# A change to a kernel

A Trainium2 kernel in Tile. Each change is traced through the code before it is run; then its result is given, and at the end why.

## The inputs

From the reference program:

~~~python
D_MODEL = 2048
BATCH = 1
SEQ = 256
DEPTH = 2
MIX_WIDTH = D_MODEL
HY_WIDTH = MIX_WIDTH // 2
HY_ORDER = 2
HY_DIRS = 2
HY_EMB = 33
HY_BANDS = (HY_EMB - 1) // 2
HY_FFN = 64
HY_RATE_MIN = 3.07
HY_RATE_MAX = 15.35
SHORT_CONV = 3
GLA_WIDTH = MIX_WIDTH - HY_WIDTH
GLA_HEADS = 4
GLA_DK = GLA_WIDTH // (2 * GLA_HEADS)
GLA_DV = GLA_WIDTH // GLA_HEADS
GLA_RANK = 16
GLA_TAU = 16.0
GLA_CHUNK = 64
RW_HEAD = 64
RW_HEADS = D_MODEL // RW_HEAD
RW_DECAY_LORA = 96
RW_ICLR_LORA = 96
RW_GATE_LORA = 256
RW_LOG_DECAY_MAX = 0.606531
RW_GN_EPS = 64e-5
D_FF = 4 * D_MODEL
NORM_EPS = 1e-6
N_EVEN = (DEPTH + 1) // 2
N_ODD = DEPTH // 2
PROJ_SPLITS = (3 * HY_WIDTH, GLA_HEADS * GLA_DK, GLA_HEADS * GLA_DK, GLA_WIDTH, GLA_WIDTH, GLA_RANK, GLA_RANK)
IN_WIDTH = sum(PROJ_SPLITS)
kernel_name = 'hybrid_hyena_gla_rwkv7_encoder'
_first_inputs = setup_inputs
~~~

The reference program's inputs, by name, type and shape:

~~~text
x: float32 [1, 256, 2048]
c: float32 [1, 2048]
mix_norm_g: float32 [1, 2048]
mix_ada_w: float32 [1, 2048, 6144]
mix_ada_b: float32 [1, 6144]
ab_w_in: float32 [1, 2048, 6176]
ab_w_out: float32 [1, 2048, 2048]
hy_conv_w: float32 [1, 3, 3072]
hy_conv_b: float32 [1, 3072]
hy_ffn_w1: float32 [1, 33, 64]
hy_ffn_b1: float32 [1, 64]
hy_freq1: float32 [1, 64]
hy_ffn_w2: float32 [1, 64, 64]
hy_ffn_b2: float32 [1, 64]
hy_freq2: float32 [1, 64]
hy_ffn_w3: float32 [1, 64, 4096]
hy_decay: float32 [1, 4096]
hy_skip: float32 [1, 2, 1024]
gla_up: float32 [1, 2, 16, 512]
gla_up_b: float32 [1, 2, 512]
gla_norm_g: float32 [1, 1024]
tm_norm_g: float32 [1, 2048]
tm_ada_w: float32 [1, 2048, 6144]
tm_ada_b: float32 [1, 6144]
rw_mu: float32 [1, 6, 2048]
rw_w_r: float32 [1, 2048, 2048]
rw_w_k: float32 [1, 2048, 2048]
rw_w_v: float32 [1, 2048, 2048]
rw_w0: float32 [1, 2, 2048]
rw_w1: float32 [1, 2, 2048, 96]
rw_w2: float32 [1, 2, 96, 2048]
rw_a0: float32 [1, 2, 2048]
rw_a1: float32 [1, 2, 2048, 96]
rw_a2: float32 [1, 2, 96, 2048]
rw_g1: float32 [1, 2048, 256]
rw_g2: float32 [1, 256, 2048]
rw_k_k: float32 [1, 2048]
rw_k_a: float32 [1, 2048]
rw_r_k: float32 [1, 32, 64]
rw_gn_g: float32 [1, 2048]
rw_gn_b: float32 [1, 2048]
rw_w_o: float32 [1, 2048, 2048]
ffn_norm_g: float32 [2, 2048]
ffn_ada_w: float32 [2, 2048, 6144]
ffn_ada_b: float32 [2, 6144]
ffn_w1: float32 [2, 2048, 8192]
ffn_w2: float32 [2, 8192, 2048]
final_norm_g: float32 [2048]
~~~

## The kernel

This version passes the check below. Parts that the changes do not touch are left out, as marked.

~~~python
# ... lines 1 to 5 stand in the diff
F32 = mybir.dt.float32
F32R = mybir.dt.float32r
AF = mybir.ActivationFunctionType
ALU = mybir.AluOpType
AX = mybir.AxisListType
PSUM = bass.MemoryType.PSUM
P = 128
T = 256
D = 2048
KT = D // P
NB = 512
KG = 4
FF = 8192
EPS = 1e-6
SUBS = ("mix", "f0", "tm", "f1")
# ... lines 21 to 27 stand in the diff
def _cols(v):
    return np.asarray(v).reshape(-1, P).T
class _Pack:
    def __init__(self):
        self.parts, self.at, self.n = [], {}, 0
    def add(self, name, a):
        full = np.zeros((P, a.shape[1]), np.float32)
        full[: a.shape[0]] = a
        self.parts.append(full)
        self.at[name] = (self.n, a.shape[1])
# ... lines 38 to 40 left out
def _hyena_constants():
# ... lines 42 to 47 left out
    kim = f[:, T : T + P].copy()
    kre = f[:, :P].copy()
# ... lines 50 to 54 left out
    tiles = lambda a: np.concatenate(np.split(a, a.shape[0] // P, axis=0), axis=1).astype(np.float32)
# ... lines 56 to 63 left out
    same = (i[:, None] // c) == (i[None, :] // c)
# ... lines 65 to 75 left out
def _rwkv_constants():
    o = {}
    for d in range(2):
        st = _block_tri(64, True, d == 1)
# ... lines 80 to 92 left out
def layout(i):
    a = {}
    a["x"] = np.asarray(i["x"])[0]
    rows = lambda w: np.asarray(w).T.reshape(3 * KT, P, 2, D // 2)
# ... lines 97 to 175 left out
    a["fg"] = np.asarray(i["final_norm_g"]).reshape(1, D)
    a = {k: np.ascontiguousarray(v, dtype=v.dtype) for k, v in a.items()}
    return a, {**pk.at, "hc": hk.at, "rc": rk.at, "rc1": rk1.at}
class Build:
    def __init__(self, ctx, tc, A, out, at, stages=None, dbg=None):
        self.ctx, self.tc, self.nc, self.A, self.out, self.at = ctx, tc, tc.nc, A, out, at
        self.stages = stages or SUBS + ("final",)
        self.dbg = dbg or {}
        self.n = 0
        self.label = "io"
    def name(self, s="t"):
        self.n += 1
        return f"{self.label}_{s}_{self.n}"
    def t(self, pool, shape, tag, bufs=None, dt=F32):
        return pool.tile(list(shape), dt, name=self.name(tag), tag=tag, bufs=bufs)
    def pool(self, ctx, name, bufs=1, **kw):
        return ctx.enter_context(self.tc.tile_pool(name=name, bufs=bufs, **kw))
    def dump(self, key, ap):
        if key in self.dbg:
            self.nc.sync.dma_start(self.dbg[key], ap)
    def run(self):
        nc, ctx, A = self.nc, self.ctx, self.A
        self.const = self.pool(ctx, "const")
        self.wp = self.pool(ctx, "wp", bufs=3)
# ... lines 200 to 205 stand in the diff
        self.ps = self.pool(ctx, "ps", bufs=4, space=PSUM)
        npv = A["pv"].shape[1]
        self.pv = self.t(self.const, [P, npv], "pv")
        nc.sync.dma_start(self.pv, A["pv"])
        self.xstack = ctx.enter_context(ExitStack())
        self.ones = self.t(self.const, [P, P], "ones")
        nc.vector.memset(self.ones, 1.0)
        self.ident = self.v("ident")
        self.s = self.t(self.const, [P, D], "s")
        nc.sync.dma_start(self.s, A["c"].partition_broadcast(P))
        for b in range(4):
            u, sb = self.t(self.tmp, [P, NB], "u"), self.s[:, b * NB : (b + 1) * NB]
            nc.scalar.activation(u, sb, AF.Tanh, scale=0.5)
            nc.vector.tensor_scalar(u, u, 0.5, 0.5, ALU.mult, ALU.add)
            nc.vector.tensor_tensor(sb, sb, u, ALU.mult)
        self.ada_left = {(s, i): KT for s in self.stages if s in SUBS for i in range(3)}
        self.ada_next, self.ada_sum, self.ada_out, self.ada_done = [], {}, {}, {}
        self.label = self.stages[0]
        if self.stages[0] != "mix":
            self.load_x()
        for s in SUBS:
            if s in self.stages:
                self.label = s
                self.rate = RATE[s]
                if s[0] == "f":
                    self.ffn(s)
                elif s == "mix":
                    self.mix()
                else:
                    self.rwkv()
        self.final()
    def load_x(self):
        self.open_x(self.A["x"].rearrange("(j p) d -> p j d", p=P))
        self.ssq = self.t(self.small, [P, 2, 4], "ssq")
# ... lines 240 to 251 stand in the diff
    def ada_load(self):
        left, s = self.ada_left, self.label
        todo = [(s, 2)] if not left.get((s, 0)) and not left.get((s, 1)) else []
        if s == "mix" and left.get((s, 0)) != left.get((s, 1)):
            todo = [(s, 1)]
        todo += [(q, i) for q in SUBS for i in range(2)]
        for u in todo:
            if left.get(u):
                w = self.t(self.wp, [P, 2, D // 2], "w")
                i = KT - left[u]
                self.nc.sync.dma_start(w, self.A["ada_" + u[0]][u[1] * KT + i])
                left[u] -= 1
                return [*u, i, w, 0]
    def bg(self, n=1):
        for _ in range(n):
            while len(self.ada_next) < 2:
                u = self.ada_load()
                if u is None:
                    break
                self.ada_next.append(u)
# ... lines 272 to 279 left out
    def bg_gen(self, n):
        for _ in range(n):
            if self.bg():
                yield 1
    def need(self, s, third, i=KT - 1):
        while self.ada_done.get((s, third), -1) < i:
            assert self.bg()
        return self.ada_out[(s, third)]
    def ada_half(self, s, third, i, w, j):
        nc, V = self.nc, self.nc.vector
        u = (s, third)
        if i == 0 and j == 0:
            self.ada_sum[u] = self.t(self.small, [P, 2, KT], "as", bufs=4)
            self.ada_out[u] = self.t(self.small, [P, KT], f"ss{third}")
        a, r = self.ada_sum[u], self.ada_out[u]
        V.scalar_tensor_tensor(w[:, j], w[:, j], 1.0, self.s[:, j * (D // 2) : (j + 1) * (D // 2)], ALU.mult, ALU.mult, accum_out=a[:, j, i : i + 1])
        group = 2 if s == "mix" and third < 2 else 4
        if j == 0 or (i + 1) % group:
            return
        c = slice(i + 1 - group, i + 1)
        V.tensor_tensor(r[:, c], a[:, 0, c], a[:, 1, c], ALU.add)
        V.tensor_tensor(r[:, c], r[:, c], self.v(f"ab_{s}")[:, third * KT :][:, c], ALU.add)
# ... lines 302 to 316 stand in the diff
    def rstd(self, total, n, eps, shape):
        nc = self.nc
        v = self.t(self.small, shape, "rv")
        nc.vector.tensor_scalar(v, total, 1.0 / n, eps, ALU.mult, ALU.add)
# ... lines 321 to 329 left out
    def row_rstd(self):
        nc = self.nc
        tot = self.t(self.small, [P, 2], "tot")
        nc.vector.tensor_reduce(tot, self.ssq, AX.X, ALU.add)
        return self.rstd(tot, D, EPS, [P, 2])
    def norm_t(self, s, split=True):
        h, step = self.norm_steps(s, split)
        for k2 in range(KT // 2):
            step(k2)
        return (lambda k: [a[:, k % 8, :] for a in h[k // 8]]) if split else h
    def norm_steps(self, s, split=True):
        nc = self.nc
        r = self.row_rstd()
        dg = self.t(self.small, [P, 2, P], "dg", bufs=1)
        for j in range(2):
            nc.vector.tensor_scalar(dg[:, j, :], self.ident, r[:, j : j + 1], None, ALU.mult)
        if split:
            h = [[self.t(self.hp, [P, KT // 2, T], "h", dt=F32R) for _ in range(2)] for _ in range(2)]
# ... lines 348 to 373 left out
    def split(self, a, hi, lo, eng=None):
        self.nc.scalar.copy(hi, a)
        (eng or self.nc.vector).tensor_tensor(lo, a, hi, ALU.subtract)
    def parts(self, w, nj=2):
        n = w.shape[1]
        for i in range(0, n, n // 2):
            a = w[:, i : i + n // 2]
            wh, wl = [self.t(self.ws, [P, n // 2, w.shape[2]], t, dt=F32R) for t in ("wh", "wl")]
# ... lines 382 to 384 left out
    def load(self, name, n, g, pools):
        p = pools[self.n % len(pools)]
        w = self.t(p, [P, KG, NB], "w")
        self.nc.sync.dma_start(w, self.A[name][n, g])
        self.due += self.rate
        while self.due >= 1.0:
            self.due -= 1.0
            self.bg()
        return w
    def prod(self, out, l, r, start, stop):
        mm = self.nc.tensor.matmul
        mm(out, lhsT=l[0], rhs=r[0], start=start, stop=False)
        mm(out, lhsT=l[0], rhs=r[1], start=False, stop=False)
        mm(out, lhsT=l[1], rhs=r[0], start=False, stop=stop)
    def feat_tiles(self, pt, k0, w, act):
        for j, wh, wl in w:
            k = k0 + j
            for q in range(4):
                c = slice(q * P, (q + 1) * P)
                self.prod(pt[q // 2][:, q % 2, :], (wh[:, c], wl[:, c]), act(k), k == 0 and q % 2 == 0, k == KT - 1 and q % 2 == 1)
    def feat_block(self, name, n, act, pools):
        pt = [self.t(self.mm, [P, 2, T], "mm") for _ in range(2)]
        for g in range(KT // KG):
            self.feat_tiles(pt, g * KG, self.parts(self.load(name, n, g, pools)), act)
        return pt
    def tok_block(self, name, n, ks, act, pools, pt=None):
        pt = pt or [self.t(self.mm, [P, NB], "mm") for _ in range(2)]
        for g in range(ks[0] // KG, ks[1] // KG):
            w = self.load(name, n, g, pools)
            for j, wh, wl in self.parts(w):
                k = g * KG + j
                hi, lo = act(k)
                for m in range(2):
                    c = slice(m * P, (m + 1) * P)
                    self.prod(pt[m], (hi[:, c], lo[:, c]), (wh, wl), k == ks[0], k == ks[1] - 1)
# ... lines 420 to 432 stand in the diff
    def hc(self, name):
        o, n = self.at["hc"][name]
        return self.hcv[:, o : o + n]
    def sine(self, ps, b, f):
        nc = self.nc
        pool = self.tmp
        y = self.t(pool, [64, T], "u")
        nc.vector.tensor_scalar(y, ps, self.hc(b)[:64], self.hc(f)[:64], ALU.add, ALU.mult)
# ... lines 441 to 452 left out
    def filters(self, bp, spec):
        nc, A = self.nc, self.A
        ps = self.t(self.ps, [64, T], "ps")
        nc.tensor.matmul(ps, lhsT=self.hc("hy_w1")[:33], rhs=self.hc("zT")[:33], start=True, stop=True)
        f = self.sine(ps, "hy_ffn_b1", "hy_freq1")
        ps = self.t(self.ps, [64, T], "ps")
        nc.tensor.matmul(ps, lhsT=self.hc("hy_w2")[:64], rhs=f, start=True, stop=True)
        f = self.sine(ps, "hy_ffn_b2", "hy_freq2")
        F, Fi, Fa = self.hc("F"), self.hc("Fim0"), self.hc("Fa0")
        yield 1
        for o in range(2):
            fil = []
            for d in range(2):
# ... lines 466 to 472 left out
                for tt in range(2):
                    q = self.t(bp, [P, 1024], "b")
                    nc.scalar.activation(q, dk, AF.Exp, scale=self.hc("nt")[:, tt : tt + 1])
                    for b in range(2):
                        sl = slice(b * NB, (b + 1) * NB)
# ... lines 478 to 495 left out
            for b in range(2):
                sl = slice(b * NB, (b + 1) * NB)
# ... lines 498 to 510 left out
    def spectral(self, bp, src, k, cb):
        nc = self.nc
        F = self.hc("F")
        sl = slice(cb * NB, (cb + 1) * NB)
# ... lines 515 to 533 left out
    def short_conv(self, bp, pt, n):
        nc = self.nc
        u = self.t(bp, [P, 4, T], "b")
        for q in range(4):
            c = n * 4 + q
            w = [self.v(f"cw{j}")[:, c : c + 1] for j in range(3)]
            src = pt[q // 2][:, q % 2, :]
# ... lines 541 to 557 left out
    def hyena(self, bp, yp, spec, lhs, cb, first):
# ... lines 559 to 561 left out
        k0 = self.spectrum(spec, 0)
# ... lines 563 to 581 left out
    def gla(self, bp, yp, lhs):
        nc, A = self.nc, self.A
# ... lines 584 to 589 left out
        for k, wh, wl in self.parts(wlr):
# ... lines 591 to 645 left out
        for tt in range(2):
            aa = [att[:, tt, :], self.t(self.tmp, [P, NB], "u")]
            for d in range(2):
                pt = self.t(self.ps, [P, H, P], "ps")
                for h in range(H):
                    sl = slice(tt * P, (tt + 1) * P)
# ... lines 652 to 654 left out
        S = {}
        for step in range(3):
            for d in range(2):
                c = step if d == 0 else 3 - step
                nxt = c + 1 if d == 0 else c - 1
                rows = slice((c % 2) * 64, (c % 2) * 64 + 64)
# ... lines 661 to 679 left out
        for tt in range(2):
# ... lines 681 to 700 left out
            for h in range(H):
                sl = slice(h * T, (h + 1) * T)
# ... lines 703 to 713 left out
    def mix(self):
        nc = self.nc
        with ExitStack() as st:
            self.lp = self.pool(st, "lp")
            bp = self.pool(st, "bp", bufs=13, reuse_waits="tile")
# ... lines 719 to 730 left out
            for k2 in range(KT // 2):
                ws = {}
# ... lines 733 to 747 left out
            yp = self.pool(st, "yp", bufs=4, reuse_waits="tile")
            y = [self.hyena(bp, yp, spec, lhs, cb, first) for cb in range(2)]
            y += self.gla(bp, yp, lhs)
            yh = [[self.t(self.hp, [P, KT // 2, T], "h", dt=F32R) for _ in range(2)] for _ in range(2)]
            for i in range(4):
                if "y" in self.dbg:
                    nc.sync.dma_start(self.dbg["y"][:, 4 * i : 4 * i + 4, :], y[i])
                for q in range(0, 4, 2):
                    c = slice(i % 2 * 4 + q, i % 2 * 4 + q + 2)
                    self.split(y[i][:, q : q + 2, :], *(a[:, c, :] for a in yh[i // 2]))
            yl = lambda k: [a[:, k % 8, :] for a in yh[k // 8]]
        self.open_x(self.A["x"].rearrange("(j p) d -> p j d", p=P))
        for n in range(4):
            pt = self.tok_block("w_out", n, (0, KT), yl, [self.wp])
            self.residual("mix", n, pt)
# ... lines 763 to 767 left out
    def pt(self, shape):
        if self.npt is not None:
            self.npt += 1
        return self.t(self.ps, shape, "ps") if self.npt is None or self.npt % 2 else self.t(self.mm, shape, "mm")
    def weave(self, *streams):
        live = [[0.0, *g] if len(g) == 3 else [0.0, *g, 0] for g in streams if g[0] is not None]
        while live:
            s = min(live, key=lambda s: (s[0] + 0.5) / s[2])
            s[0] += 1
            if s[3]:
                with self.tc.high_priority(s[3]):
                    done = next(s[1], None) is None
            else:
# ... lines 781 to 786 stand in the diff
                yield 1
    def inv_sqrt(self, v, pool, tag, bufs=None):
        nc = self.nc
        r, q = (self.t(pool, list(v.shape), tag, bufs=bufs) for _ in range(2))
        nc.scalar.activation(r, v, AF.Ln)
        nc.scalar.activation(r, r, AF.Exp, scale=-0.5)
        nc.vector.scalar_tensor_tensor(q, r, -0.5, r, ALU.mult, ALU.mult)
        nc.vector.tensor_tensor(q, q, v, ALU.mult)
# ... lines 795 to 803 stand in the diff
        def ahead(i):
# ... lines 805 to 815 stand in the diff
        for i in range(tiles // 2):
            x, v = nxt
            if 2 * i + 2 < tiles:
                nxt = ahead(i + 1)
            for k in range(2):
                yield 2 * i + k, [a[:, k, :] for a in x], [a[:, k, :] for a in v]
    def rwkv_linear(self, name, n, j, out):
        steps = self.stream(name, n, self.xd[j], KT)
        yield next(steps)
        pt = [self.t(self.mm, [P, 2, T], "mm") for _ in range(2)]
# ... lines 826 to 832 stand in the diff
            self.nc.scalar.copy(out[:, 2 * q : 2 * q + 2, :], pt[q])
        yield 1
    def in_turn(self, gens, lead):
        for i, g in enumerate(gens):
            n = 18 if i == 0 else 17
            for j in range(n):
                if j == n - lead and i + 1 < len(gens):
                    next(gens[i + 1])
# ... lines 841 to 857 stand in the diff
        self.ab = [tc.dram_tile([P, 2304], F32, name=f"ab{p}") for p in range(16)]
# ... lines 859 to 865 stand in the diff
            self.pc = self.t(kp, [P, 16, 2, 4], "pc")
            self.ksc = self.t(kp, [P, 2, KT], "ksc")
            nc.vector.tensor_scalar(self.ksc[:, 0, :], self.v("ka"), 0.5, None, ALU.mult)
            nc.vector.tensor_scalar(self.ksc[:, 1, :], self.v("ka"), -0.5, 1.0, ALU.mult, ALU.add)
            vp = self.pool(st, "vp", reuse_waits="tile")
            vt = {}
            def values(n, pool):
                def tiles():
                    vt[n] = self.t(pool, [P, 4, T], "v")
# ... lines 875 to 881 stand in the diff
                self.rcv[n] = self.t(pool, [P, A[n].shape[1]], n)
                nc.scalar.dma_start(self.rcv[n], A[n])
            self.hw = self.t(rk, [97, 2, T], "hw")
            self.ha = self.t(rk, [97, 2, T], "ha")
            kr = {}
            def keys(n):
                k, r = (self.t(rk, [P, 4, T], t, bufs=2) for t in ("k", "r"))
                kr[n] = [r, k]
                yield from self.rwkv_linear("rw_k", n, 2, lambda: k)
                kr[n] += self.norm_keys(rk, n, k)
            mains = [g for n in range(4) for g in (keys(n), self.rwkv_linear("rw_r", n, 0, lambda n=n: kr[n][0]))]
            mains = self.in_turn(mains + [values(0, vp)], LD)
            with ExitStack() as st2:
                self.hp = self.pool(st2, "hp", bufs=4, reuse_waits="tile")
                h, norm = self.norm_steps("tm", False)
                xx = [self.t(self.hp, [P, 8, T], "h") for _ in range(2)]
# ... lines 898 to 904 left out
                nc.scalar.dma_start(xs, self.x)
                self.xstack.close()
                self.rate = 0.0
                mixes = self.spill_mixes(h, xx)
# ... lines 909 to 915 stand in the diff
                    r, k, kk, kh = kr[n]
                    up = [None, None]
                    def lane(o):
                        for i in range(2):
                            p = 4 * n + 2 * i + o
                            if o == 0:
                                up[i] = self.t(p1, [97, 4, T], "up", bufs=2)
                                nc.sync.dma_start(up[i], A["rw_up"][p // 2])
                            c = p % 4
                            yield from self.rwkv_keys(p1, p, r[:, c, :], k[:, c, :], kk[:, c, :], kh[:, c, :], up[i][:, :, o * P : (o + 1) * P])
                    def late():
                        for _ in range(3):
                            yield 1
# ... lines 929 to 951 stand in the diff
                    if p < 15:
# ... lines 953 to 995 stand in the diff
                u = self.t(self.tmp, [P, 2, T], "u")
                for q in range(2):
                    self.mixed(h, xx, j, k + q, u[:, q, :])
                self.nc.sync.dma_start(self.xd[j][:, k : k + 2, :], u)
                yield 1
    def lora(self, h, xx):
        nc, A = self.nc, self.A
        acc = [self.t(self.ps, [P, 2, T], "ps") for _ in range(3)]
        for k in range(KT):
            if k % 2 == 0:
                w = self.t(self.wp, [P, 2, 640], "w")
                nc.sync.dma_start(w, A["rw_lo"][k // 2])
            for n, j in enumerate((1, 4, 5)):
                m = 96 if n < 2 else P
                z = self.t(self.tmp, [P, T], "u")
                self.mixed(h, xx, j, k, z)
                for d in range(2):
                    c0 = n * 192 + d * m
                    nc.tensor.matmul(acc[n][:m, d, :], lhsT=w[:, k % 2, c0 : c0 + m], rhs=z, start=k == 0 and d == 0, stop=k == KT - 1 and d == 1)
# ... lines 1015 to 1019 left out
        nc.scalar.copy(ha[:96], acc[1][:96])
        nc.scalar.activation(hg, acc[2], AF.Tanh, scale=0.5)
        nc.gpsimd.tensor_scalar(hg, hg, 0.5, 0.5, ALU.mult, ALU.add)
    def norm_keys(self, rp, n, k):
        nc = self.nc
        V = nc.vector
        col = lambda i: self.v("kk")[:, 4 * n + i : 4 * n + i + 1]
        ss = self.t(rp, [P, 4, T], "kk", bufs=2)
# ... lines 1028 to 1040 left out
    def rwkv_keys(self, rp, p, r, k, kk, kh, up):
        nc, A = self.nc, self.A
        V, Gp, S, PE = nc.vector, nc.gpsimd, nc.scalar, nc.tensor
# ... lines 1044 to 1050 left out
        for d in range(2):
# ... lines 1052 to 1087 left out
            pts = []
# ... lines 1089 to 1104 left out
        pt = self.pt([P, T])
        PE.matmul(pt, lhsT=self.rc("bo"), rhs=kr, start=True, stop=True)
# ... lines 1107 to 1110 left out
    def invert(self, b):
        nc, V = self.nc, self.nc.vector
        nd = self.nd[b]
        e = self.t(self.ep, [P, 32, 32], "E")
        for d in range(2):
            for quad in range(4):
                src = bass.AP(tensor=nd.tensor, offset=nd.offset + 32 * quad * 2048 + 1024 * d + 32 * (quad % 2), ap=[[64, 16], [2048, 32], [1, 32]])
# ... lines 1118 to 1130 left out
        for d in range(2):
            ps = slice(64 * d, 64 * d + 64)
# ... lines 1133 to 1136 left out
    def pair_load(self, rp, p):
# ... lines 1138 to 1150 left out
        for quad in range(4):
            rows, h = slice(32 * quad, 32 * quad + 32), quad % 2
# ... lines 1153 to 1157 left out
    def pair_prep(self, rp, z, v):
        nc = self.nc
        V, Gp, S, PE = nc.vector, nc.gpsimd, nc.scalar, nc.tensor
        halves = (slice(0, 64), slice(64, 128))
        c4 = lambda ap: ap.rearrange("p (c t) -> p c t", t=64)
        X, Tt, N = z["X"], z["T"], z["N"]
        z["v"] = v
        z["S"], z["Q"], z["BKT"], z["M"] = ([None] * 4, [None] * 4), [], [], []
        vp = self.pt([P, 4, P])
# ... lines 1167 to 1170 left out
        for d in range(2):
            Q = self.t(rp, [P, 4, 2, 64], "Q", bufs=6)
# ... lines 1173 to 1200 left out
        for d in range(2):
# ... lines 1202 to 1208 left out
            for cc in range(2):
                r1 = slice(64 * cc, 64 * cc + 32)
                V.tensor_scalar(y[r1], pt[r1], -1.0, None, ALU.mult)
            yield 1
            pt = self.pt([P, 4, 32])
            for n in range(4):
                for cc in range(2):
                    r1, r2 = slice(64 * cc, 64 * cc + 32), slice(64 * cc + 32, 64 * cc + 64)
                    if d == 0:
                        PE.matmul(pt[r1, n, :], lhsT=Tt[r1, n, :], rhs=y[r1, n, :], start=True, stop=True, tile_position=(64 * cc, 64 * cc))
                    else:
                        PE.matmul(pt[r2, n, :], lhsT=y[r1, n, :], rhs=X[r1, 4 + n, :32], start=True, stop=True, tile_position=(64 * cc, 64 * cc + 32))
            for cc in range(2):
                rr = slice(64 * cc + 32 * d, 64 * cc + 32 * d + 32)
                S.copy(X[rr, 4 * d : 4 * d + 4, 32 * (1 - d) : 32 * (1 - d) + 32], pt[rr])
            yield 1
    def pair_chain(self, rp, z):
        nc = self.nc
        V, Gp, S, PE = nc.vector, nc.gpsimd, nc.scalar, nc.tensor
        halves = (slice(0, 64), slice(64, 128))
        X, p = z["X"], z["p"]
        z["r"] = self.t(rp, [P, 2, T], "r", bufs=2)
        nc.sync.dma_start(z["r"], self.ab[p][:, :2048].rearrange("p (d n) -> p d n", d=2)[:, :, T : 2 * T])
        z["bon"] = self.t(rp, [P, T], "bon", bufs=4)
        nc.sync.dma_start(z["bon"], self.ab[p][:, 2048:])
        z["g2"] = self.t(rp, [P, 2, P], "g2", bufs=3)
        nc.sync.dma_start(z["g2"], self.A["rw_g2"][p // 4][:, :, p % 4 * P : p % 4 * P + P])
        st = [None, None]
        for step in range(4):
            cs = (step, 3 - step)
            r0 = []
            for d, c in enumerate(cs):
# ... lines 1241 to 1258 stand in the diff
            for d, c in enumerate(cs):
                Q, pc = z["Q"][d], self.pc[:, p, d, :]
# ... lines 1261 to 1267 stand in the diff
                else:
                    V.scalar_tensor_tensor(new, pt, pc[:, c : c + 1], st[d], ALU.mult, ALU.add)
                S.copy(Q[:64, nx, 0, :], new[:64])
                V.tensor_copy(Q[64:, nx, 1, :], new[64:])
                z["S"][d][nx] = new
# ... lines 1273 to 1278 stand in the diff
            pt = self.pt([P, T])
            for step in range(4):
                c = step if d == 0 else 3 - step
                cs = slice(c * 64, c * 64 + 64)
                for hd in range(2):
                    hs = halves[hd]
                    if step:
                        PE.matmul(pt[hs, cs], lhsT=z["S"][d][c][hs, :], rhs=z["r"][hs, d, cs], start=True, stop=False)
                    PE.matmul(pt[hs, cs], lhsT=z["Q"][d][:, c, hd, :], rhs=z["M"][d][:, hd, c, 64:], start=step == 0, stop=True)
            if d == 0:
                S.copy(o, pt)
            else:
                V.tensor_tensor(o, o, pt, ALU.add)
            yield 1
    def pair_tail(self, rp, z, yd):
        nc = self.nc
        V, Gp, S, PE = nc.vector, nc.gpsimd, nc.scalar, nc.tensor
        p, o, bon = z["p"], z["o"], z["bon"]
        col = lambda n: self.v(n)[:, p : p + 1]
        pt = self.pt([P, T])
        PE.matmul(pt, lhsT=self.rc("bo"), rhs=o, start=True, stop=True)
        Gp.tensor_tensor(bon, bon, z["v"], ALU.mult)
        yield 1
        V.scalar_tensor_tensor(o, pt, -1.0 / 64.0, o, ALU.mult, ALU.add)
        sq = self.t(rp, [P, T], "gn", bufs=4)
        S.activation(sq, o, AF.Square)
        yield 1
        pt = self.pt([P, T])
        PE.matmul(pt, lhsT=self.rc("bo"), rhs=sq, start=True, stop=True)
        yield 1
        va = self.t(rp, [P, T], "gn", bufs=4)
        V.tensor_scalar(va, pt, 1.0 / 64.0, 64e-5, ALU.mult, ALU.add)
        rs, q = self.inv_sqrt(va, rp, "gn", 4)
        yield 1
        V.scalar_tensor_tensor(rs, q, 1.5, rs, ALU.add, ALU.mult)
        V.tensor_tensor(o, o, rs, ALU.mult)
        S.activation(o, o, AF.Identity, scale=col("rw_gn_g"), bias=col("rw_gn_b"))
        yield 1
        Gp.tensor_tensor(o, o, bon, ALU.add)
        pt = self.pt([P, T])
        for j in range(2):
# ... lines 1320 to 1326 stand in the diff
        with ExitStack() as st:
            hid_p = self.pool(st, "hid", bufs=8, reuse_waits="tile")
            wx = self.pool(st, "wx", bufs=2, reuse_waits="tile")
            pools = [self.wp, wx]
            h = self.norm_t(s)
            for half in range(2):
                hid = []
                for n in range(8):
                    if n % 2 == 0:
                        hid.append([self.t(hid_p, [P, 8, T], "hid", dt=F32R) for _ in range(2)])
                    pt = self.feat_block(f"w1_{l}", 8 * half + n, h, pools)
                    for q in range(2):
                        u = self.t(self.tmp, [P, 2, T], "u")
                        nc.scalar.activation(u, pt[q], AF.Relu)
                        nc.vector.tensor_tensor(u, u, u, ALU.mult)
                        c = slice((n % 2) * 4 + 2 * q, (n % 2) * 4 + 2 * q + 2)
                        self.split(u, *(a[:, c, :] for a in hid[-1]), nc.gpsimd)
                act = lambda k: [a[:, k % 8, :] for a in hid[k // 8 - 4 * half]]
                for n in range(D // NB):
                    pt = self.tok_block(f"w2_{l}", n, (32 * half, 32 * half + 32), act, pools)
                    self.residual(s, n, pt, half == 1)
    def final(self):
        self.label = "fin"
        nc = self.nc
        if "final" not in self.stages:
# ... lines 1352 to 1358 stand in the diff
            for b in range(4):
                sl = slice(b * NB, (b + 1) * NB)
                nc.vector.scalar_tensor_tensor(self.x[:, j, sl], self.x[:, j, sl], r[:, j : j + 1], fg[:, sl], ALU.mult, ALU.mult)
            nc.sync.dma_start(ov[:, j, :], self.x[:, j, :])
def kernel(**inputs):
    import concourse.bacc as bacc
    import concourse.tile as tile
    from concourse.bass_utils import run_bass_kernel_spmd
    arrays, at = layout(inputs)
    nc = bacc.Bacc("TRN2", target_bir_lowering=False, num_devices=1)
    A = {n: nc.dram_tensor(f"in_{n}", a.shape, mybir.dt.from_np(a.dtype), kind="ExternalInput").ap() for n, a in arrays.items()}
    out = nc.dram_tensor("out", (T, D), F32, kind="ExternalOutput").ap()
    with tile.TileContext(nc) as tc, ExitStack() as ctx:
        Build(ctx, tc, A, out, at).run()
    r = run_bass_kernel_spmd(nc, [{f"in_{n}": a for n, a in arrays.items()}], core_ids=[0])
    return r.results[0]["out"].reshape(1, T, D)
~~~

## The check

Each version is built for the chip and then run in the instruction-level simulator with its race detector on. The run must end, and the outputs must be finite and agree with the reference within bounds. A version can fail by a data race, a semaphore race, a deadlock, NaN or inf, wrong values, a read of memory that it has not written, or a refusal by the build. The simulator fills memory that was never written with NaN and refuses most reads of bytes that still belong to an earlier tile. Tile gives a tile its slot at its first write; tiles of one tag take their slots in the order in which the code first writes them, while other ready work may be reordered; a deadlock over slots is found when the kernel is built.

## Change 1, to the kernel above

~~~diff
--- before.py
+++ after.py
@@ -1,5 +1,5 @@
 import math
-from contextlib import ExitStack
+from contextlib import ExitStack, nullcontext
 import numpy as np
 import concourse.bass as bass
 from concourse import mybir
@@ -21,7 +21,10 @@
 FX, FN, NU, XD = 4, 2, 1, 4
 RATE = {"mix": 1.8, "f0": 1.3, "tm": 0.8, "f1": 0.8}
 HA, HB, HN, HT = 1000, 1000, 0, 0
-BG, IV, CH, MT, B0, M0, M1, WO, LD = 3, 12, 7, 6, 2, 4, 4, 15, 4
+LG, MK, GBF, XS = 2, 7, 1, 4
+W1, W2, X1, X2 = 2, 2, 1, 1
+BG, IV, CH, MT, B0, M0, M1, WO, LD = 3, 12, 7, 5, 2, 4, 4, 15, 4
+PK = 8
 def _weight_blocks(w):
     k, n = w.shape
     return w.reshape(k // (KG * P), KG, P, n // NB, NB).transpose(3, 0, 2, 1, 4)
@@ -200,6 +203,8 @@
         self.due, self.rate = 0.0, 0.0
         self.small = self.pool(ctx, "small", bufs=2)
         self.tmp = self.pool(ctx, "tmp", bufs=4)
+        self.gstack = ctx.enter_context(ExitStack())
+        self.open_gate()
         self.wstack = ctx.enter_context(ExitStack())
         self.open_work()
         self.mm = self.pool(ctx, "mm", bufs=4, space=PSUM)
@@ -240,12 +245,14 @@
         for j in range(2):
             for b in range(4):
                 self.square_sum(j, b)
+    def open_gate(self):
+        self.gp = self.pool(self.gstack, self.name("gp"), reuse_waits="tile")
     def open_work(self):
         self.hp = self.pool(self.wstack, self.name("hp"), bufs=4, reuse_waits="tile")
         self.ws = self.pool(self.wstack, self.name("ws"), bufs=3, reuse_waits="tile")
-    def open_x(self, src):
+    def open_x(self, src, eng=None):
         self.x = self.t(self.pool(self.xstack, self.name("xp"), side="right", reuse_waits="tile"), [P, 2, D], "x")
-        self.nc.scalar.dma_start(self.x, src)
+        (eng or self.nc.scalar).dma_start(self.x, src)
     def v(self, name):
         o, n = self.at[name]
         return self.pv[:, o : o + n]
@@ -302,15 +309,19 @@
         if third == 1:
             V.scalar_tensor_tensor(r[:, c], r[:, c], 1.0, self.v(f"g_{s}")[:, c], ALU.add, ALU.mult)
         elif third == 2:
-            if i + 1 == group:
-                self.gate = self.t(self.const, [P, D], "gate")
-            dg = self.t(self.tmp, [P, 4, P], "u")
-            pt = self.t(self.ps, [P, 4, P], "ps")
-            for q in range(4):
-                V.tensor_scalar(dg[:, q], self.ident, r[:, i - 3 + q : i - 2 + q], None, ALU.mult)
-                nc.tensor.matmul(pt[:, q], lhsT=self.ones, rhs=dg[:, q], start=True, stop=True)
-            nc.scalar.copy(self.gate[:, (i - 3) * P : (i + 1) * P], pt)
+            if i + 1 == group and s != "tm":
+                self.gate = self.t(self.gp, [P, D], "gate")
+            if s != "tm":
+                self.spread(r, i // 4, self.gate[:, (i - 3) * P : (i + 1) * P])
         self.ada_done[u] = i
+    def spread(self, r, n, out):
+        nc = self.nc
+        dg = self.t(self.tmp, [P, 4, P], "u")
+        pt = self.t(self.ps, [P, 4, P], "ps")
+        for q in range(4):
+            nc.vector.tensor_scalar(dg[:, q], self.ident, r[:, 4 * n + q : 4 * n + q + 1], None, ALU.mult)
+            nc.tensor.matmul(pt[:, q], lhsT=self.ones, rhs=dg[:, q], start=True, stop=True)
+        nc.scalar.copy(out, pt)
     def square_sum(self, j, b):
         junk = self.t(self.tmp, [P, NB], "u")
         self.nc.scalar.activation(junk, self.x[:, j, b * NB : (b + 1) * NB], AF.Square, accum_out=self.ssq[:, j, b : b + 1])
@@ -420,13 +431,18 @@
         return pt
     def residual(self, s, n, pt, last=True):
         nc = self.nc
-        self.need(s, 2)
+        r = self.need(s, 2)
         sl = slice(n * NB, (n + 1) * NB)
+        if s == "tm":
+            gate = self.t(self.rp, [P, NB], "gb", bufs=GBF)
+            self.spread(r, n, gate)
+        else:
+            gate = self.gate[:, sl]
         if n == 0 and last:
             self.ssq = self.t(self.small, [P, 2, 4], "ssq")
         for m in range(2):
             u = self.t(self.tmp, [P, NB], "u")
-            nc.vector.tensor_tensor(u, pt[m], self.gate[:, sl], ALU.mult)
+            nc.vector.tensor_tensor(u, pt[m], gate, ALU.mult)
             nc.vector.tensor_tensor(self.x[:, m, sl], self.x[:, m, sl], u, ALU.add)
             if last:
                 self.square_sum(m, n)
@@ -781,6 +797,8 @@
                 done = next(s[1], None) is None
             if done:
                 live.remove(s)
+    def paced(self):
+        return self.tc.issue_after(self.marks[-LG]) if LG and len(self.marks) >= LG else nullcontext()
     def take(self, gen, n):
         for _ in range(n):
             if gen is not None and next(gen, None) is not None:
@@ -795,9 +813,15 @@
         return r, q
     def mixed(self, h, xx, j, k, o):
         self.nc.vector.scalar_tensor_tensor(o, xx[k // 8][:, k % 8, :], self.v(f"mu{j}")[:, k : k + 1], h[k // 8][:, k % 8, :], ALU.mult, ALU.add)
-    def open_linear(self, st, bufs):
+    def open_linear(self, st, bufs, fine, finex):
+        self.fine, self.finex = fine, finex
         self.ws = self.pool(st, self.name("ws"), bufs=bufs, reuse_waits="tile")
         self.xt = self.pool(st, self.name("xt"), bufs=bufs, reuse_waits="tile")
+    def split_weights(self, w, v):
+        m = 2 * NB // self.fine
+        flat = lambda a, j: a.rearrange("p k n -> p (k n)")[:, j * m : (j + 1) * m]
+        for j in range(self.fine):
+            self.split(flat(w, j), *(flat(a, j) for a in v))
     def stream(self, name, n, src, tiles):
         nc = self.nc
         w = [self.load(name, n, 0, [self.wp])]
@@ -805,11 +829,13 @@
             u = self.t(self.xt, [P, 2, T], "xu", bufs=2)
             nc.sync.dma_start(u, src[:, 2 * i : 2 * i + 2, :])
             x = [self.t(self.xt, [P, 2, T], t, dt=F32R) for t in ("xh", "xl")]
-            self.split(u, *x, nc.gpsimd)
+            for j in range(self.finex):
+                c = slice(j * T // self.finex, (j + 1) * T // self.finex)
+                self.split(u[:, :, c], *(a[:, :, c] for a in x), nc.gpsimd)
             if i % 2 == 1 and 2 * i + 2 < tiles:
                 w.append(self.load(name, n, i // 2 + 1, [self.wp]))
             v = [self.t(self.ws, [P, 2, NB], t, dt=F32R) for t in ("wh", "wl")]
-            self.split(w[i // 2][:, 2 * (i % 2) : 2 * (i % 2) + 2], *v)
+            self.split_weights(w[i // 2][:, 2 * (i % 2) : 2 * (i % 2) + 2], v)
             return x, v
         nxt = ahead(0)
         yield 1
@@ -826,7 +852,8 @@
         for k, x, w in steps:
             for q in range(4):
                 c = slice(q * P, (q + 1) * P)
-                self.prod(pt[q // 2][:, q % 2, :], [a[:, c] for a in w], x, k == 0 and q % 2 == 0, k == KT - 1 and q % 2 == 1)
+                with self.paced() if q == 0 else nullcontext():
+                    self.prod(pt[q // 2][:, q % 2, :], [a[:, c] for a in w], x, k == 0 and q % 2 == 0, k == KT - 1 and q % 2 == 1)
             yield 1
         out = out()
         for q in range(2):
@@ -841,17 +868,58 @@
                 next(g)
                 yield 1
             next(g, None)
-    def rwkv_out(self, yd, n, pt, tiles):
-        steps = self.stream("rw_o", n, yd, tiles)
-        yield next(steps)
-        pt += [self.t(self.mm, [P, NB], "mm") for _ in range(2)]
-        for k, y, w in steps:
-            for m in range(2):
-                self.prod(pt[m], [a[:, m * P : (m + 1) * P] for a in y], w, k == 0, False)
-            yield 1
+    def rwkv_out(self, yd, ns, k0, k1, pts, pool):
+        nc = self.nc
+        self.npt = None
+        for n in ns:
+            if n not in pts:
+                pts[n] = [self.t(pool, [P, NB], "mm" if pool is self.mm else "ps") for _ in range(2)]
+                if k0:
+                    for m in range(2):
+                        u = self.t(self.tmp, [P, NB], "u")
+                        nc.sync.dma_start(u, self.part[2 * (n - 2) + m])
+                        nc.tensor.matmul(pts[n][m], lhsT=self.ident, rhs=u, start=True, stop=False)
+        units = [(i, n) for i in range(k0 // 2, k1 // 2) for n in ns]
+        w, x = [], {}
+        def load(u):
+            a = self.t(self.wp, [P, 2, 2, NB], "w")
+            for s, (i, n) in enumerate(units[2 * u : 2 * u + 2]):
+                nc.sync.dma_start(a[:, s], self.A["rw_o"][n, i // 2][:, i % 2 * 2 : i % 2 * 2 + 2])
+            w.append(a)
+        def ahead(u):
+            i, n = units[u]
+            if i not in x:
+                x.clear()
+                x[i] = [self.t(self.xt, [P, 2, T], t, dt=F32R) for t in ("xh", "xl")]
+                y = self.t(self.xt, [P, 2, T], "xu", bufs=2)
+                nc.sync.dma_start(y, yd[:, 2 * i : 2 * i + 2, :])
+                self.split(y, *x[i], nc.gpsimd)
+            if u % 2 == 1 and u + 1 < len(units):
+                load(u // 2 + 1)
+            v = [self.t(self.ws, [P, 2, NB], t, dt=F32R) for t in ("wh", "wl")]
+            self.split_weights(w[u // 2][:, u % 2], v)
+            return x[i], v
+        def ready(u):
+            return u == len(units) or self.tails >= min(2 * units[u][0] + 2, 14)
+        load(0)
+        while not ready(0):
+            yield 1
+        nxt = ahead(0)
+        for u, (i, n) in enumerate(units):
+            y, v = nxt
+            while not ready(u + 1):
+                yield 1
+            if u + 1 < len(units):
+                nxt = ahead(u + 1)
+            for k in range(2):
+                for m in range(2):
+                    with self.paced() if m == 0 else nullcontext():
+                        self.prod(pts[n][m], [a[:, k, m * P : (m + 1) * P] for a in y], [a[:, k, :] for a in v], i + k == 0, 2 * i + k == KT - 1)
+                yield 1
     def rwkv(self):
         nc, A, tc = self.nc, self.A, self.tc
         self.wstack.close()
+        self.gstack.close()
         xs = tc.dram_tile([P, 2, D], F32, name="x_spill")
         self.xd = {j: tc.dram_tile([P, KT, T], F32, name=f"mix{j}") for j in (0, 2, 3)}
         yd = tc.dram_tile([P, KT, T], F32, name="y_spill")
@@ -859,7 +927,7 @@
         self.nd = [tc.dram_tile([P, 2, 1024], F32, name=f"nd{b}") for b in range(4)]
         self.rx = [tc.dram_tile([4, 32, 1024], F32, name=f"rx{b}") for b in range(4)]
         self.rt = [tc.dram_tile([4, 32, 1024], F32, name=f"rt{b}") for b in range(4)]
-        self.npt = 0
+        self.npt, self.marks, self.tails = 0, [], 0
         with ExitStack() as st:
             kp = self.pool(st, "kp", reuse_waits="tile")
             self.hg = self.t(kp, [P, 2, T], "hg")
@@ -875,7 +943,7 @@
                     return vt[n]
                 yield from self.rwkv_linear("rw_v", n, 3, tiles)
             st1 = st.enter_context(ExitStack())
-            self.open_linear(st1, 3)
+            self.open_linear(st1, 3, W1, X1)
             rk = self.pool(st1, "rk", reuse_waits="tile")
             self.rcv = {}
             for n, pool in (("rc", kp), ("rc1", rk)):
@@ -909,7 +977,8 @@
                 for _ in range(8):
                     next(mixes)
                 self.weave((self.lora(h, xx), 16), (mixes, 16), (self.take(mains, 35), 35))
-            self.ep = self.pool(st, "ep", side="right", reuse_waits="tile")
+            se = st.enter_context(ExitStack())
+            self.ep = self.pool(se, "ep", side="right", reuse_waits="tile")
             with st1:
                 p1 = self.pool(st1, "p1", reuse_waits="tile")
                 for n in range(4):
@@ -929,23 +998,32 @@
                         yield from lane(1)
                     self.weave((self.take(mains, 34), 34 if n < 3 else 17), (lane(0), 21), (late(), 24), (self.invert(n - 1) if n else None, 34))
             with ExitStack() as st1:
-                self.open_linear(st1, 2)
+                self.open_linear(st1, 2, W2, X2)
                 p2 = self.pool(st1, "p2", reuse_waits="tile")
                 tc.keep_in_program_order(nc.scalar.preload_act_table_set("natural_log_exp_and_others"))
                 inv = self.invert(3)
                 Z = [self.pair_load(p2, p) for p in range(2)]
-                main = values(1, p2)
+                pts = {}
+                self.part = tc.dram_tile([4, P, NB], F32, name="part")
+                def work():
+                    for n in range(1, 4):
+                        yield from values(n, (vp, p2)[n % 2])
+                    if PK:
+                        yield from self.rwkv_out(yd, (2, 3), 0, PK, pts, self.mm)
+                        for n in (2, 3):
+                            for m in range(2):
+                                u = self.t(self.tmp, [P, NB], "u")
+                                nc.scalar.copy(u, pts[n][m])
+                                nc.sync.dma_start(self.part[2 * (n - 2) + m], u)
+                            del pts[n]
+                    yield from self.rwkv_out(yd, (0, 1), 0, 14, pts, self.mm)
+                    yield from self.rwkv_out(yd, (2,), PK, 14, pts, self.ps)
+                main = work()
                 for _ in self.take(main, M0):
                     pass
                 self.weave((self.pair_prep(p2, Z[0], vt[0][:, 0, :]), 12), (self.take(main, M1), M1))
-                chains, pt0, pt1 = {}, [], []
+                chains, self.rp = {}, p2
                 for p in range(18):
-                    if p in (3, 7):
-                        main = values(p // 4 + 2, (vp, p2)[p // 4 % 2])
-                        next(main)
-                    if p == WO - 1:
-                        main = self.rwkv_out(yd, 0, pt0, 14)
-                        next(main)
                     if p < 16:
                         chains[p] = self.pair_chain(p2, Z[p])
                     nx = None
@@ -953,43 +1031,40 @@
                         nx = self.pair_prep(p2, Z[p + 1], vt[(p + 1) // 4][:, (p + 1) % 4, :])
                     if p < 14:
                         Z.append(self.pair_load(p2, p + 2))
-                    if p == 17:
-                        self.npt = None
-                        other = self.rwkv_out(yd, 1, pt1, 14)
+                    mt = MT[p] if isinstance(MT, tuple) else MT
                     self.weave(
-                        (other, 15) if p == 17 else (None, 1),
                         (chains[p - 1], 6, HB) if 0 < p < 17 else (None, 1),
                         (self.take(chains[p], CH), CH, HA) if p < 16 else (None, 1),
                         (nx, 12, HN),
                         (self.pair_tail(p2, Z[p - 2], yd) if p > 1 else None, 8, HT),
-                        (self.take(main, MT), MT) if main is not None and p not in (3, 7, WO - 1) else (None, 1),
+                        (self.take(main, mt) if p < 17 else main, mt),
                         (self.take(inv, IV), IV) if p * IV < 34 else (self.bg_gen(BG), BG) if p >= B0 else (None, 1),
                     )
+                    if p == 33 // IV:
+                        se.close()
+                    if p == XS:
+                        self.open_x(xs, nc.sync)
+                self.last = [Z[14 + i]["o"] for i in range(2)]
+                self.marks = []
+                run = lambda *a: [None for _ in self.rwkv_out(yd, *a)]
+                run((3,), PK, 14, pts, self.ps)
                 y = [self.t(self.xt, [P, 2, T], t, dt=F32R) for t in ("xh", "xl")]
-                for i in range(2):
-                    self.split(Z[14 + i]["o"], *(a[:, i, :] for a in y))
-                for n, pt in enumerate((pt0, pt1)):
-                    w = self.load("rw_o", n, 3, [self.wp])
+                for q, o in enumerate(self.last):
+                    self.split(o, *(a[:, q, :] for a in y))
+                w = None
+                for n in range(4):
+                    if n % 2 == 0:
+                        w = self.t(self.wp, [P, 2, 2, NB], "w")
+                        for i in range(2):
+                            nc.sync.dma_start(w[:, i], self.A["rw_o"][n + i, 3][:, 2:])
                     v = [self.t(self.ws, [P, 2, NB], t, dt=F32R) for t in ("wh", "wl")]
-                    self.split(w[:, 2:], *v)
-                    for i in range(2):
+                    self.split_weights(w[:, n % 2], v)
+                    for k in range(2):
                         for m in range(2):
-                            self.prod(pt[m], [a[:, i, m * P : (m + 1) * P] for a in y], [a[:, i, :] for a in v], False, i == 1)
+                            self.prod(pts[n][m], [a[:, k, m * P : (m + 1) * P] for a in y], [a[:, k, :] for a in v], False, k == 1)
+                    self.residual("tm", n, pts[n])
+        self.open_gate()
         self.open_work()
-        yh = [[self.t(self.hp, [P, 8, T], "h", dt=F32R) for _ in range(2)] for _ in range(2)]
-        for k in range(0, KT, 2):
-            u = self.t(self.tmp, [P, 2, T], "u")
-            nc.sync.dma_start(u, yd[:, k : k + 2, :])
-            self.split(u, *(a[:, k % 8 : k % 8 + 2, :] for a in yh[k // 8]))
-        if "y" in self.dbg:
-            nc.sync.dma_start(self.dbg["y"], yd)
-        self.open_x(xs)
-        for n, pt in enumerate((pt0, pt1)):
-            self.residual("tm", n, pt)
-        yl = lambda k: [a[:, k % 8, :] for a in yh[k // 8]]
-        for n, pool in ((2, self.ps), (3, self.mm)):
-            pt = [self.t(pool, [P, NB], "ps" if n == 2 else "mm") for _ in range(2)]
-            self.residual("tm", n, self.tok_block("rw_o", n, (0, KT), yl, [self.wp], pt))
     def spill_mixes(self, h, xx):
         for j in (2, 0, 3):
             for k in range(0, KT, 2):
@@ -1241,18 +1316,22 @@
                 rows = halves[c % 2]
                 pt = self.pt([P, 2, 64])
                 for hd in range(2):
-                    PE.matmul(pt[rows, hd, :], lhsT=z["M"][d][:, hd, c, :64], rhs=z["Q"][d][:, c, hd, :], start=True, stop=True)
+                    mark = PE.matmul(pt[rows, hd, :], lhsT=z["M"][d][:, hd, c, :64], rhs=z["Q"][d][:, c, hd, :], start=True, stop=True)
                 R0 = self.t(rp, [P, 2, 64], "R0", bufs=6)
                 (S.copy if d == 0 else V.tensor_copy)(R0[rows], pt[rows])
                 r0.append(R0)
+            if MK & 1:
+                self.marks.append(mark.ins)
             yield 1
             for d, c in enumerate(cs):
                 rows, Q = halves[c % 2], z["Q"][d]
                 pt = self.pt([P, 64])
                 for hd in range(2):
-                    PE.matmul(pt[halves[hd], :], lhsT=X[rows, 4 * d + 2 * hd + c // 2, :], rhs=r0[d][rows, hd, :], start=True, stop=True)
+                    mark = PE.matmul(pt[halves[hd], :], lhsT=X[rows, 4 * d + 2 * hd + c // 2, :], rhs=r0[d][rows, hd, :], start=True, stop=True)
                 V.tensor_scalar(Q[:64, c, 0, :], pt[:64], -1.0, None, ALU.mult)
                 S.activation(Q[64:, c, 1, :], pt[64:], AF.Copy, scale=-1.0)
+            if MK & 2:
+                self.marks.append(mark.ins)
             yield 1
             if step == 3:
                 break
@@ -1261,7 +1340,7 @@
                 nx = c + 1 if d == 0 else c - 1
                 pt = self.pt([P, 64])
                 for hd in range(2):
-                    PE.matmul(pt[halves[hd], :], lhsT=z["BKT"][d][:, c, halves[hd]], rhs=Q[:, c, hd, :], start=True, stop=True)
+                    mark = PE.matmul(pt[halves[hd], :], lhsT=z["BKT"][d][:, c, halves[hd]], rhs=Q[:, c, hd, :], start=True, stop=True)
                 new = self.t(rp, [P, 64], "S", bufs=12)
                 if step == 0:
                     V.tensor_scalar(new, pt, pc[:, c : c + 1], None, ALU.mult)
@@ -1273,6 +1352,8 @@
                 if step < 2:
                     st[d] = self.t(rp, [P, 64], "SP", bufs=4)
                     Gp.tensor_scalar(st[d], new, pc[:, nx : nx + 1], None, ALU.mult)
+            if MK & 4:
+                self.marks.append(mark.ins)
             yield 1
         z["o"] = o = self.t(rp, [P, T], "o", bufs=3)
         for d in range(2):
@@ -1320,7 +1401,9 @@
             PE.matmul(pt, lhsT=z["g2"][:, j, :], rhs=self.hg[:, j, :], start=j == 0, stop=j == 1)
         yield 1
         V.tensor_tensor(o, o, pt, ALU.mult)
-        nc.sync.dma_start(yd[:, p, :], o)
+        if p < 14:
+            nc.sync.dma_start(yd[:, p, :], o)
+        self.tails += 1
     def ffn(self, s):
         nc = self.nc
         l = int(s[1])
@@ -1352,7 +1435,7 @@
             nc.sync.dma_start(self.out.rearrange("(j p) d -> p j d", p=P), self.x)
             return
         r = self.row_rstd()
-        fg = self.t(self.const, [P, D], "gate")
+        fg = self.t(self.gp, [P, D], "gate")
         nc.scalar.dma_start(fg, self.A["fg"].partition_broadcast(P) if hasattr(self.A["fg"], "partition_broadcast") else self.A["fg"].to_broadcast([P, D]))
         ov = self.out.rearrange("(j p) d -> p j d", p=P)
         for j in range(2):
~~~

### Trace

1. The diff, hunk by hunk.
   - Import of `nullcontext`. Constants: `LG=2`, `MK=7`, `GBF=1`, `XS=4`, `W1,W2,X1,X2=2,2,1,1`, `PK=8`, `MT` 6 to 5.
   - `run`: new `gstack` and pool `gp`, opened before `wstack`. `open_x` takes an engine.
   - `ada_half`: the gate tile moves from `const` to `gp` and is not made for `tm`. The PSUM broadcast becomes `spread`, with tag "u" in `tmp` and tag "ps" in `self.ps`.
   - `residual`: for `tm`, a tile "gb" [128,512] in `self.rp`, filled by `spread` for each n.
   - `paced`: an ordering edge behind `marks[-2]`.
   - `open_linear`, `split_weights`, `stream`: finer splits, with the same tags.
   - `rwkv_linear`: pacing on q == 0.
   - `rwkv_out`: rewritten for lists of n and a k range, with `pts`, `part`, and PSUM pool `mm` or `ps`.
   - `rwkv`: `gstack` closed, `ep` on its own stack, `work()` generator, x reload at p == 4, final loop of prods and residuals inside the `p2` scope. Old tail removed.
   - `pair_chain`: marks. `pair_tail`: y stored only for p < 14, `tails` counter. `final`: `fg` in `gp`.

2. Does stack order hold for `gp`? It is opened before `wstack`. `rwkv` closes `wstack` and then `gstack`, and later opens gate and then work. That is last in, first out. The f0 gate is read only by f0's residual, before the close. During `tm`, `ada_load` yields third 2 only for the current label, and for `tm` no gate is made. The `s != "tm"` tests close this.

3. Is `ep` closed too early? `se.close()` runs at p == 33 // 12 = 2. `inv` is taken 12 steps at p = 0, 1, 2, which is 36 against its budget of 34. `open_x` at p = 4 then opens on the right side after `ep` has been popped. `xs` was written by `nc.scalar.dma_start(xs, self.x)` and is a tracked DRAM tile, so the reload on sync gets its wait. The readers of x come later, first in the residuals.

4. Values timing. `work` is advanced M0+M1 = 6 steps, then 5 per p. `values(1)` takes about 18 steps and ends around p = 2, and `pair_prep` first uses `vt[1]` for pair 4, at p = 3. `values(2)` ends near step 36, at p = 5, and is needed for pair 8 at p = 7. `values(3)` ends near step 54, at p = 9, and is needed for pair 12 at p = 11. Each name exists before its read. `vt[2]` reuses the `vp` slot of `vt[0]`, whose last reader is `pair_tail(3)`, traced at p = 5. That tail does not depend on `vt[2]`, so the wait resolves.

5. First `rwkv_out((2, 3), 0, 8, pts, mm)`. `self.npt = None`, so from here `self.pt` returns only "ps" tiles. `pts[2]` and `pts[3]` take 2 + 2 = 4 "mm" tiles of [128,512] fp32, 2048 bytes or one bank each, which fills the pool's `bufs=4`. Units are 4 values of i times 2 n = 8. `start` holds at i + k == 0, which is only the first k of each tile, and each tile has its own bank. `stop` never holds here. The partial sums are copied to "u" and stored to `part`, then `del pts[n]`.

6. Is y read before it is written? `ready(u)` needs `tails >= 2i+2`. For i = 0 that is two tails, i.e. pairs 0 and 1, stored before `self.tails += 1`. For i = 6 it is 14, and pairs 0..13 are stored. Pairs 14 and 15 come from `self.last`: tag "o" has 3 slots and pairs 14 and 15 are the last two, so both remain live. This is sound.

7. Second call `rwkv_out((0, 1), 0, 14, pts, mm)`. It takes 4 "mm" banks, free once the ScalarE copies of step 5 are done. These four stay open until the final loop's prods with `stop` at k == 1 and their residuals.

8. Third call `rwkv_out((2,), 8, 14, pts, ps)`. `2 not in pts` after the delete, so two "ps" tiles are made. `k0` is 8, so u is loaded from `part[0]`, `part[1]` and multiplied by the identity with `start=True`. This seeds through the PE, which sets the written bits; the Trainium skill's PSUM page says to put a nonzero seed through the PE or to add it after evacuation. Two "ps" banks remain.

9. At p == 17 the weave uses `main` itself, so it runs to exhaustion and call three is complete. `run((3,), 8, 14, pts, ps)` follows. `3 not in pts`, so two more "ps" tiles are made and seeded from `part[2]`, `part[3]`. "ps" holders are now `pts[2][0]`, `pts[2][1]`, `pts[3][0]`, `pts[3][1]`: 4 of `self.ps = self.pool(ctx, "ps", bufs=4, space=PSUM)`. "mm" holders are `pts[0]`, `pts[1]`: 4 of 4. All 8 banks of a partition, the number on the PSUM page, are open.

10. Does the final loop need another bank? For n = 0 the prods finish `pts[0]`, then `self.residual("tm", 0, pts[0])`. With `s == "tm"` it calls `self.spread(r, n, gate)`, whose line is `pt = self.t(self.ps, [P, 4, P], "ps")`. This is a fifth live "ps" tile, first written by `nc.tensor.matmul(pt[:, q], ...)`.

11. Which event frees a "ps" slot? `pts[2]` is last read by `nc.vector.tensor_tensor(u, pt[m], gate, ALU.mult)` in the residual of n = 2; `pts[3]` in that of n = 3. Could the scheduler move the n = 2 residual ahead? Its `gate` is the "gb" tile filled by `spread(r, 2, gate)`, which itself needs a "ps" tile. That tile comes after the spread tile of n = 0 in the order of the tag. Furthermore, "gb" has `GBF = 1` slot, held in order by n = 0. So n = 2 cannot go first.

12. Could spread(0) take its slot before `pts[3]`? Tiles of one tag are first written in code order, and `run((3,), ...)` is traced before the loop, so `pts[3]` holds its slots first. Could the release of "mm" banks help? `pts[0]` is released only after its residual, which waits for spread(0), and "mm" is a different pool in any case. The cycle is complete: spread(0) waits for a "ps" slot; the slots wait for residual 2 or 3; these wait for spread 2 or 3; those wait for spread(0).

13. Remaining places. The pacing edge points from a later matmul to an earlier traced PE instruction, and `marks` is emptied before `run`. It adds no backward edge in the printed code. The finer splits cover the same columns: `m = 2*512/2 = 512`, two flat pieces of 1024. `fg` in `gp` uses the reopened pool. SBUF growth of "gb" is 2048 bytes per partition in `p2`; that total cannot be formed from the printed lines.

14. Weighing. The arithmetic of y, `part` and the accumulation groups holds, and no unordered access turned up. The ninth PSUM bank demanded by `spread` inside the first `tm` residual is certain on every schedule and should be met while the kernel is built. The forecast is a deadlock over slots of the tag "ps".

Verdict before the run: it deadlocks (chance of passing: 4 in 100).

### Result

The version deadlocked.

~~~text
DeadlockException: Deadlock detected!
Tile tm_ps_4372_23607 (needed by I-23609, InstMatmult from kernel.py::323) is waiting for a slot of tag 'ps' of pool 'ps' (bufs=4); all of that tag's slots are held by tm_ps_4323_23408, tm_ps_4324_23409, tm_ps_4344_23493, tm_ps_4345_23494.
Tile f1_w_4473_24198 (needed by I-24199, InstDMACopy from kernel.py::269) is waiting for a slot of tag 'w' of pool 'wp' (bufs=3); all of that tag's slots are held by f1_w_4447_23947, f1_w_4457_24064, f1_w_4467_24137.
If the tiles on a line above must be live at the same time, raise bufs= for their tag or give some of them another tag.
  line 1454, in kernel: with tile.TileContext(nc) as tc, ExitStack() as ctx:
~~~

## Trying a fix

Steps 9 to 12 of the trace found this fault. tm_ps_4372_23607 is the "ps" tile of spread(0). The holders tm_ps_4323_23408, tm_ps_4324_23409, tm_ps_4344_23493 and tm_ps_4345_23494 are pts[2] and pts[3]. The f1_w line is likely downstream. A repair must leave spread a bank.

~~~diff
--- before.py
+++ after.py
@@ -1048,5 +1048,4 @@
                 self.marks = []
                 run = lambda *a: [None for _ in self.rwkv_out(yd, *a)]
-                run((3,), PK, 14, pts, self.ps)
                 y = [self.t(self.xt, [P, 2, T], t, dt=F32R) for t in ("xh", "xl")]
                 for q, o in enumerate(self.last):
@@ -1054,4 +1053,6 @@
                 w = None
                 for n in range(4):
+                    if n == 2:
+                        run((3,), PK, 14, pts, self.mm)
                     if n % 2 == 0:
                         w = self.t(self.wp, [P, 2, 2, NB], "w")
~~~

Until n == 2, `pts[2]` alone holds "ps" tiles, so spread has two slots. `pts[3]` then takes "mm" slots that the first residuals free. The first `w` is already split, so it holds no "wp" slot against the moved call. New risk: y keeps one of two "xh" and "xl" slots while three x pairs pass through the other, each freed by its own products. SBUF space and faults behind the deadlock remain, but the slot counts favour a pass. Chance of passing: 82 in 100.

The patched version stopped with an error in the simulator.

~~~text
RuntimeError: Attempt to read from psum tensor tm_mm_3709_20763 but that data is in the middle of an accumulation group. 
~~~

### A second try, on top of the first

The slot deadlock is gone, and a fault that it hid now shows. The message names tm_mm_3709_20763, a "mm" tile read inside an open accumulation group. The first `rwkv_out` call covers k 0 to 7 (`PK` is 8), then `nc.scalar.copy(u, pts[n][m])` reads `pts[2]` and `pts[3]`. The stop flag is `2 * i + k == KT - 1`, or 15, so no matmul closes those groups: step 5 notes this without its consequence. The fault came with the new partial sum. The last product before the copy must carry stop. Calls ending at 14 must stay open, because the final loop adds pairs 14 and 15 and stops there. So the flag belongs at k1 - 1, for k1 below 14 only. The other printed reads of `pts`, in `residual`, follow a stop.

~~~diff
--- before.py
+++ after.py
@@ -915,5 +915,5 @@
                 for m in range(2):
                     with self.paced() if m == 0 else nullcontext():
-                        self.prod(pts[n][m], [a[:, k, m * P : (m + 1) * P] for a in y], [a[:, k, :] for a in v], i + k == 0, 2 * i + k == KT - 1)
+                        self.prod(pts[n][m], [a[:, k, m * P : (m + 1) * P] for a in y], [a[:, k, :] for a in v], i + k == 0, k1 < 14 and 2 * i + k == k1 - 1)
                 yield 1
     def rwkv(self):
~~~

In the first call the last unit of each n has i = 3, so k = 1 gives 7 = k1 - 1 and stop is set on the third matmul of that product, before the copy. The old flag was false in every call, so calls ending at 14 are unchanged. No tile, slot or dependency is added, and the kernel already builds. What remains is a fault later in the simulation: the seeded sums, the spilled x or the last residuals have not yet been compared. Chance of passing: 87 in 100.

The patched version passed the check.

The passing run confirms that neither the slot cycle nor the refused read is left. Moving the call for n = 3 and its pool cures the deadlock. It gives up an overlap: the sums of `pts[3]` wait for "mm" slots that the first residuals free. The last patch, the stop flag, only quiets the check, for the matmuls compute the same without it. The patched version was not run on a chip.

## Why change 1 failed

The deadlock rests on a rule from the check's description: tiles of one tag are first written in code order, so `pts[2]` and `pts[3]` fill the four "ps" slots before any spread, and each is released only after its residual. Before the change the gate was filled in `ada_half`, one PSUM tile at a time, and the residuals read the finished gate from SBUF.

The second fault has its own rule: for matmuls issued as in this kernel, the simulator refuses a read of PSUM data inside an accumulation group, and only the stop flag closes a group. The old `rwkv_out` left its groups open too, but nothing read them until the last products set stop. The Trainium skill's PSUM page says that the last-matmul flag has no observable effect and that hardware allows a synchronised read in the middle of a group. The sums that the copies take are therefore the same with or without the flag, and only the checker objects; there the patch cures the fault for the check.

On a chip. The build stops while the instructions are being ordered, so no program exists and nothing reaches a chip.

The trace in hindsight. The forecast of a deadlock was right, and by the real cause; steps 9 to 12 decided it. One step is false, and one leaves a gap. Step 4 says "advanced M0+M1 = 6 steps"; the constants give M0 = 4 and M1 = 4, so 8. With 18 steps per block, `values(1)` ends at 8 + 10 = 18, in p = 1, not "around p = 2"; the ends in p = 5 and p = 9 stand. Step 14 is right that the arithmetic holds, but it passes over the refused read. Step 5 had seen that stop never holds there and that the sums are then copied, and did not join the two; the check refuses that read. The passing run settles the values and the SBUF space for the patched version.

To carry over. When a change keeps PSUM accumulators open across a loop, count the tiles of each tag live at every helper call inside that loop, and check whether the helper needs a slot that only a later trip can free. When it splits an accumulation into ranges, see that stop is set before every read: the simulator asks for it, though the chip's sums do not depend on it.
